# A change to a kernel

A Trainium2 kernel in Tile for eight cores. Each change is traced through the code before it is run; then its result is given, and at the end why.

## The inputs

From the reference program:

~~~python
D_MODEL = 1024
BATCH = 1
SEQ = 1024
DEPTH = 1
M_HEADS = 4
M_QK_DIM = 128
M_V_DIM = 256
M_QK = M_HEADS * M_QK_DIM
M_WIDTH = M_HEADS * M_V_DIM
M_CHUNK = 64
CONV_WIDTH = 4
A_HEADS = 8
A_HEAD_DIM = 64
A_V_DIM = 2 * A_HEAD_DIM
A_QK = A_HEADS * 2 * A_HEAD_DIM
A_WIDTH = A_HEADS * A_V_DIM
Q_BLOCK = 128
ROPE_THETA = 500000.0
ROPE_DIMS = A_HEAD_DIM // 4
EPS = 1e-6
SPLIT_SIZES = (2 * M_QK, M_WIDTH, 4 * M_HEADS, M_WIDTH, M_WIDTH, A_QK, A_QK, A_WIDTH, A_WIDTH, 2 * D_MODEL)
IN_COLS = sum(SPLIT_SIZES)
kernel_name = "hybrid_mlstm_diffattn_gated_block"
_drawn_inputs = setup_float32
def setup_float32(seed: int = 0) -> dict:
    key = jax.random.key(0)
    ks = jax.random.split(key, 16)
    f32 = jnp.float32
    nrm = lambda k, shp, s: (jax.random.normal(k, shp, f32) * s)
    x = nrm(ks[0], (BATCH, SEQ, D_MODEL), 1.0)
    pre_norm_g = 1.0 + nrm(ks[1], (DEPTH, D_MODEL), 0.02)
    w_in = nrm(ks[2], (DEPTH, D_MODEL, IN_COLS), D_MODEL ** -0.5)
    conv_w = nrm(ks[3], (DEPTH, CONV_WIDTH, 2 * M_QK), CONV_WIDTH ** -0.5)
    conv_b = nrm(ks[4], (DEPTH, 2 * M_QK), 0.02)
    f_base = jnp.linspace(3.0, 6.0, M_HEADS, dtype=f32)
    zero = jnp.zeros((M_HEADS,), f32)
    gate_base = jnp.stack([zero, f_base, zero, f_base])[None]
    gate_b = gate_base + nrm(ks[5], (DEPTH, 4, M_HEADS), 0.1)
    m_norm_g = 1.0 + nrm(ks[6], (DEPTH, M_WIDTH), 0.02)
    lambda_qk = nrm(ks[7], (DEPTH, 4, A_HEAD_DIM), 0.1)
    a_norm_g = 1.0 + nrm(ks[8], (DEPTH, A_V_DIM), 0.02)
    w_branch_m = nrm(ks[9], (DEPTH, M_WIDTH, D_MODEL), M_WIDTH ** -0.5)
    w_branch_a = nrm(ks[10], (DEPTH, A_WIDTH, D_MODEL), A_WIDTH ** -0.5)
    b_merge = nrm(ks[11], (DEPTH, 2 * D_MODEL), 0.02)
    w_out = nrm(ks[12], (DEPTH, D_MODEL, D_MODEL), D_MODEL ** -0.5)
    post_norm_g = 1.0 + nrm(ks[13], (DEPTH, D_MODEL), 0.02)
    return {"x": x, "pre_norm_g": pre_norm_g, "w_in": w_in, "conv_w": conv_w, "conv_b": conv_b,
            "gate_b": gate_b, "m_norm_g": m_norm_g, "lambda_qk": lambda_qk, "a_norm_g": a_norm_g,
            "w_branch_m": w_branch_m, "w_branch_a": w_branch_a, "b_merge": b_merge, "w_out": w_out,
            "post_norm_g": post_norm_g}
def setup_float32(seed=0):
    import zlib
    import numpy as np
    out = dict(_drawn_inputs(seed))
    spreads = {}
    factors = {'conv_b': 7.969, 'm_norm_g': 7.125, 'a_norm_g': 4.69, 'b_merge': 8.0, 'post_norm_g': 3.88}
    for name, (base, spread) in spreads.items():
        noise = np.random.default_rng([zlib.crc32(name.encode()), seed]).standard_normal(out[name].shape)
        drawn = base * np.exp(spread * noise) if base else spread * noise
        out[name] = __import__('jax').numpy.asarray(drawn.astype(out[name].dtype))
    for name, factor in factors.items():
        out[name] = (out[name] * factor).astype(out[name].dtype)
    return out
def setup_inputs():
    return {k: jnp.asarray(v).astype(jnp.bfloat16) for k, v in setup_float32(0).items()}
~~~

## The kernel

This version passes the check below.

~~~python
import numpy as np
import concourse.bass as bass
import concourse.tile as tile
from concourse import mybir
from concourse.masks import make_identity
from concourse.kernels.custom_comms.mesh import (
    tile_mesh_allgather_device,
    tile_mesh_alltoall_device,
)
F32 = mybir.dt.float32
BF = mybir.dt.bfloat16
ALU = mybir.AluOpType
ACTF = mybir.ActivationFunctionType
AX = mybir.AxisListType
GROUPS = [list(range(8))]
EPS = 1e-6
LAM_INIT = 0.2
def input_shard_spec():
    return {}
def bc(ap, axis, n):
    u = ap.unsqueeze(axis)
    shape = list(u.shape)
    shape[axis] = n
    return u.to_broadcast(shape)
def rope_tables():
    inv = 500000.0 ** (-np.arange(0, 16, 2, dtype=np.float32) / 16.0)
    ang = np.arange(1024, dtype=np.float32)[:, None] * inv[None, :]
    cs = np.stack([np.cos(ang), np.sin(ang)], axis=1).astype(np.float32)
    return np.ascontiguousarray(cs.reshape(8, 128, 2, 8).transpose(1, 2, 0, 3))
def kernel(tc, ins, outs):
    nc = tc.nc
    V, S, G, T, SY = nc.vector, nc.scalar, nc.gpsimd, nc.tensor, nc.sync
    out = outs[0]
    pid = nc.partition_id()
    x, w_in = ins["x"], ins["w_in"]
    head = pid // 2
    rope_dram = nc.inline_tensor(rope_tables(), name="rope_tab")
    mw_dram = nc.dram_tensor("mw_rows", [2, 2, 8, 128], BF)
    with (
        tc.sbuf_pool(name="const", bufs=1) as cp,
        tc.sbuf_pool(name="work", bufs=2) as wp,
        tc.psum_pool(name="ps", bufs=1) as pp,
    ):
        def mm(name="mm"):
            return pp.tile([128, 512], F32, name=name, tag="mm", bufs=2)
        def tpt():
            return pp.tile([128, 1024], BF, name="tp", tag="tp", bufs=1)
        xt = cp.tile([128, 8, 1024], BF, name="xt", tag="xt")
        xr = x[0].rearrange("(t p) d -> p t d", p=128)
        wTq = cp.tile([128, 8, 2, 128], BF, name="wTq", tag="wTq")
        wTg = cp.tile([128, 8, 2, 128], BF, name="wTg")
        wN = cp.tile([128, 8, 912], BF, name="wN", tag="wN")
        wN1, wN2 = wN[:, :, 0:400], wN[:, :, 400:912]
        def wcol(off, n=128):
            return w_in[0, :, bass.ds(off, n)].rearrange("(k p) c -> p k c", p=128)
        gcol_b = cp.tile([128, 8], BF, name="gcol_b")
        cw_b = cp.tile([128, 2, 4], BF, name="cw_b")
        cb_r = cp.tile([1, 2, 128], BF, name="cb_r")
        rope = cp.tile([128, 2, 8, 8], F32, name="rope")
        gb_b = cp.tile([128, 4], BF, name="gb_b")
        bm_b = cp.tile([128, 2], BF, name="bm_b")
        ng_b = cp.tile([128, 2], BF, name="ng_b")
        lqk_b = cp.tile([128, 4, 64], BF, name="lqk_b")
        xo = cp.tile([128, 1024], BF, name="xo")
        pg_b = cp.tile([128, 1024], BF, name="pg_b")
        SY.dma_start(out=xt[:, 0, :], in_=xr[:, 0, :])
        S.dma_start(out=xt[:, 1, :], in_=xr[:, 1, :])
        SY.dma_start(out=xt[:, 2:4, :], in_=xr[:, 2:4, :])
        SY.dma_start(out=wTq[:, :, 0, :], in_=wcol(head * 128))
        SY.dma_start(out=wTq[:, :, 1, :], in_=wcol(512 + head * 128))
        S.dma_start(out=gcol_b[:], in_=ins["pre_norm_g"][0].rearrange("(k p) -> p k", p=128))
        SY.dma_start(out=xt[:, 4:6, :], in_=xr[:, 4:6, :])
        SY.dma_start(out=xt[:, 6:8, :], in_=xr[:, 6:8, :])
        for b in range(3):
            SY.dma_start(out=wN1[:, :, b * 128:(b + 1) * 128], in_=wcol(4112 + 1024 * b + pid * 128))
        SY.dma_start(out=wN1[:, :, 384:400], in_=w_in[0, :, 2048:2064].rearrange("(k p) c -> p k c", p=128))
        for i in range(2):
            SY.dma_start(out=cw_b[:, i, :],
                         in_=ins["conv_w"][0, :, bass.ds(512 * i + head * 128, 128)].rearrange("j c -> c j"))
            SY.dma_start(out=cb_r[:, i, :], in_=ins["conv_b"][0:1, bass.ds(512 * i + head * 128, 128)])
        SY.dma_start(out=gb_b[:], in_=ins["gate_b"][0:1, :, bass.ds(head, 1)].rearrange("o g h -> o (g h)").to_broadcast([128, 4]))
        SY.dma_start(out=rope[:], in_=rope_dram[:])
        for b, off in enumerate((1024, 2064, 3088, 7184)):
            SY.dma_start(out=wN2[:, :, b * 128:(b + 1) * 128], in_=wcol(off + pid * 128))
        SY.dma_start(out=lqk_b[:], in_=ins["lambda_qk"][0:1].rearrange("o a b -> o (a b)").to_broadcast([128, 256]))
        for b in range(2):
            SY.dma_start(out=wTg[:, :, b, :], in_=wcol(8208 + 1024 * b + pid * 128))
        for i in range(2):
            SY.dma_start(out=bm_b[:, i:i + 1],
                         in_=ins["b_merge"][0:1, bass.ds(1024 * i + pid * 128, 128)].rearrange("o c -> c o"))
        SY.dma_start(out=ng_b[:, 0:1], in_=ins["m_norm_g"][0:1, bass.ds(pid * 128, 128)].rearrange("o c -> c o"))
        SY.dma_start(out=ng_b[:, 1:2], in_=ins["a_norm_g"][0:1, :].rearrange("o c -> c o"))
        w_ba = cp.tile([128, 8, 1024], BF, name="w_ba", tag="xt")
        SY.dma_start(out=w_ba[:], in_=ins["w_branch_a"][0].rearrange("(k p) c -> p k c", p=128))
        SY.dma_start(out=xo[:], in_=x[0, bass.ds(pid * 128, 128), :])
        SY.dma_start(out=pg_b[:], in_=ins["post_norm_g"][0:1, :].to_broadcast([128, 1024]))
        ident = cp.tile([128, 128], BF, name="ident")
        make_identity(nc, ident[:])
        mhalf = cp.tile([128, 8], F32, name="mhalf")
        V.memset(mhalf[:], -0.5)
        identf = cp.tile([128, 128], F32, name="identf")
        V.tensor_copy(identf[:], ident[:])
        onesf = cp.tile([128, 128], F32, name="onesf")
        V.memset(onesf[:], 1.0)
        onesb = cp.tile([128, 512], BF, name="onesb")
        V.memset(onesb[:], 1.0)
        tri = cp.tile([128, 2, 128], BF, name="tri")
        V.memset(tri[:], 0.0)
        for d in range(2):
            G.affine_select(out=tri[:, d, :], in_=tri[:, d, :], compare_op=ALU.is_ge, fill=-1.0e30, base=0,
                            pattern=[[1 if d == 0 else -1, 128]], channel_multiplier=-1 if d == 0 else 1)
        gcol = cp.tile([128, 8], F32, name="gcol")
        V.tensor_copy(gcol[:], gcol_b[:])
        ssq = cp.tile([128, 8], F32, name="ssq")
        var = cp.tile([128, 8], F32, name="var")
        rst = cp.tile([128, 8], F32, name="rst")
        xnT = cp.tile([128, 8, 1024], BF, name="xnT", tag="xnT")
        def xnorm(t):
            junk = wp.tile([128, 1024], BF, name="junk", tag="jb", bufs=2)
            if t % 2 == 1:
                S.activation(junk[:], xt[:, t, :], ACTF.Square, scale=1.0 / 32, accum_out=ssq[:, t:t + 1])
            else:
                V.scalar_tensor_tensor(junk[:], xt[:, t, :], 1.0 / 1024, xt[:, t, :], ALU.mult, ALU.mult,
                                       accum_out=ssq[:, t:t + 1])
            V.tensor_scalar(var[:, t:t + 1], ssq[:, t:t + 1], EPS, None, ALU.add)
            G.tensor_tensor(rst[:, t:t + 1], var[:, t:t + 1], mhalf[:, 0:1], ALU.pow)
            V.tensor_scalar(xt[:, t, :], xt[:, t, :], rst[:, t:t + 1], None, ALU.mult)
        def xtrans(hf):
            for k in range(8):
                tp = pp.tile([128, 4, 128], BF, name="tpx", tag="S", bufs=2)
                for t in range(4):
                    T.transpose(tp[:, t, :], xt[:, hf * 4 + t, k * 128:(k + 1) * 128], ident[:])
                dst = xnT[:, k, hf * 512:(hf + 1) * 512]
                src = tp[:].rearrange("p t s -> p (t s)")
                if k % 2 == 0:
                    S.activation(dst, src, ACTF.Copy, scale=gcol[:, k:k + 1])
                else:
                    V.tensor_scalar(dst, src, gcol[:, k:k + 1], None, ALU.mult)
        qk2 = cp.tile([128, 2, 1024], BF, name="qk2", tag="qk2")
        qpad = cp.tile([128, 2, 1028], BF, name="qpad", tag="qpad")
        V.memset(qpad[:, :, 0:2], 0.0)
        V.memset(qpad[:, :, 1026:1028], 0.0)
        def proj_T(w, b, hf):
            ps = mm()
            for k in range(8):
                T.matmul(ps[:], w[:, k, b, :], xnT[:, k, hf * 512:(hf + 1) * 512], start=(k == 0), stop=(k == 7))
            return ps
        for hf in range(2):
            for t in range(4):
                xnorm(hf * 4 + t)
            xtrans(hf)
            for i in range(2):
                ps = proj_T(wTq, i, hf)
                S.copy(qpad[:, i, 2 + hf * 512:2 + (hf + 1) * 512], ps[:])
        cw = cp.tile([128, 2, 4], F32, name="cw")
        V.tensor_copy(cw[:], cw_b[:])
        cdg = cp.tile([128, 2, 4, 128], BF, name="cdg", tag="cdg")
        for i in range(2):
            for j in range(4):
                V.tensor_scalar(cdg[:, i, j, :], ident[:], cw[:, i, j:j + 1], None, ALU.mult)
        aqk = cp.tile([128, 8, 2, 128], BF, name="aqk", tag="aqk")
        av = cp.tile([128, 8, 129], BF, name="av")
        V.memset(av[:, :, 128:129], 1.0)
        gn = cp.tile([128, 8, 4], F32, name="gn")
        gb = cp.tile([128, 4], F32, name="gb")
        V.tensor_copy(gb[:], gb_b[:])
        for t in range(8):
            ps = mm()
            for k in range(8):
                T.matmul(ps[:, 0:400], xnT[:, k, t * 128:(t + 1) * 128], wN1[:, k, :], start=(k == 0), stop=(k == 7))
            S.copy(aqk[:, t].rearrange("p b c -> p (b c)"), ps[:, 0:256])
            V.tensor_copy(av[:, t, 0:128], ps[:, 256:384])
            V.tensor_tensor(gn[:, t, :].unsqueeze(2), ps[:, 384:400].rearrange("p (g h) -> p g h", h=4)[:, :, bass.ds(head, 1)],
                            gb[:].unsqueeze(2), ALU.add)
        fg = gn[:, :, 1:4:2]
        ga_ = cp.tile([128, 8, 2], F32, name="ga_")
        V.scalar_tensor_tensor(ga_[:], fg, -1.0, fg, ALU.mult, ALU.max)
        S.activation(ga_[:], ga_[:], ACTF.Exp, scale=-1.0)
        S.activation(ga_[:], ga_[:], ACTF.Ln, bias=1.0)
        g4 = cp.tile([128, 4, 8], F32, name="g4")
        V.scalar_tensor_tensor(g4[:, 0:2, :].rearrange("p d t -> p t d"), fg, 0.0, ga_[:], ALU.min, ALU.subtract)
        V.tensor_copy(g4[:, 2:4, :].rearrange("p d t -> p t d"), gn[:, :, 0:4:2])
        psq = pp.tile([128, 512], F32, name="psq", tag="po", bufs=1)
        for q in range(4):
            T.transpose(psq[0:8, q * 128:(q + 1) * 128], g4[:, q, :], identf[:])
        g8 = cp.tile([8, 4, 128], F32, name="g8")
        V.tensor_copy(g8[:], psq[0:8, :].rearrange("p (q s) -> p q s", q=4))
        zz = cp.tile([8, 128], F32, name="zz")
        V.memset(zz[:], 0.0)
        F8 = cp.tile([8, 2, 128], F32, name="F8")
        u8 = cp.tile([8, 2, 128], F32, name="u8")
        cm8 = cp.tile([8, 2, 128], F32, name="cm8")
        rev = slice(None, None, -1)
        V.tensor_tensor_scan(F8[:, 0, :], g8[:, 0, :], zz[:], 0.0, ALU.add, ALU.add)
        V.tensor_tensor_scan(F8[:, 1, rev], g8[:, 1, rev], zz[:], 0.0, ALU.add, ALU.add)
        V.tensor_tensor(u8[:], g8[:, 2:4, :], F8[:], ALU.subtract)
        V.tensor_tensor_scan(cm8[:, 0, :], u8[:, 0, :], zz[:], -3.0e38, ALU.max, ALU.add)
        V.tensor_tensor_scan(cm8[:, 1, rev], u8[:, 1, rev], zz[:], -3.0e38, ALU.max, ALU.add)
        ac = cp.tile([8, 4], F32, name="ac")
        V.tensor_copy(ac[:, 0:1], F8[:, 0, 127:128])
        V.tensor_copy(ac[:, 1:2], F8[:, 1, 0:1])
        V.tensor_tensor(ac[:, 2:3], ac[:, 0:1], cm8[:, 0, 127:128], ALU.add)
        V.tensor_tensor(ac[:, 3:4], ac[:, 1:2], cm8[:, 1, 0:1], ALU.add)
        psr = pp.tile([128, 512], F32, name="psr", tag="po", bufs=1)
        for q in range(4):
            T.matmul(psr[0:1, q * 8:(q + 1) * 8], ac[:, q:q + 1], identf[0:8, 0:8], start=True, stop=True)
        row = cp.tile([1, 4, 9], F32, name="row")
        V.memset(row[:], 0.0)
        V.tensor_copy(row[:, 0:2, 0:8], psr[0:1, 0:16].rearrange("p (d t) -> p d t", d=2))
        gm = cp.tile([1, 16], F32, name="gm")
        V.tensor_copy(gm[:], psr[0:1, 16:32])
        V.tensor_tensor_scan(row[:, 2, 1:9], row[:, 0, 0:8], gm[:, 0:8], 0.0, ALU.add, ALU.max)
        V.tensor_tensor_scan(row[:, 3, 7::-1], row[:, 1, 7::-1], gm[:, 15:7:-1], 0.0, ALU.add, ALU.max)
        psb = pp.tile([128, 512], F32, name="psb", tag="po", bufs=1)
        T.matmul(psb[:, 0:36], onesf[0:1, :], row[:].rearrange("p q t -> p (q t)"), start=True, stop=True)
        T.matmul(psb[0:8, 64:65], row[:, 2, 0:8], onesf[0:1, 0:1], start=True, stop=True)
        T.matmul(psb[0:8, 65:66], row[:, 3, 1:9], onesf[0:1, 0:1], start=True, stop=True)
        bcst = cp.tile([128, 4, 9], F32, name="bcst")
        V.tensor_copy(bcst[:], psb[:, 0:36].rearrange("p (q t) -> p q t", q=4))
        ms8 = cp.tile([8, 2], F32, name="ms8")
        V.tensor_copy(ms8[:], psb[0:8, 64:66])
        A_bc = bcst[:, 0:2, 0:8]
        mst = cp.tile([128, 2, 8], F32, name="mst")
        men = cp.tile([128, 2, 8], F32, name="men")
        V.tensor_copy(mst[:, 0, :], bcst[:, 2, 0:8])
        V.tensor_copy(mst[:, 1, :], bcst[:, 3, 1:9])
        V.tensor_copy(men[:, 0, :], bcst[:, 2, 1:9])
        V.tensor_copy(men[:, 1, :], bcst[:, 3, 0:8])
        M8 = cp.tile([8, 2, 128], BF, name="M8")
        W8f = cp.tile([8, 2, 128], F32, name="W8f")
        sc = 0.25 * 128 ** -0.5
        for d in range(2):
            V.tensor_scalar(M8[:, d, :], cm8[:, d, :], ms8[:, d:d + 1], -1.0, ALU.max, ALU.mult)
            S.activation(W8f[:, d, :], M8[:, d, :], ACTF.Exp, bias=ms8[:, d:d + 1])
        SY.dma_start(out=mw_dram[0].rearrange("d t s -> t d s"), in_=M8[:])
        Mb = cp.tile([128, 2, 8, 128], BF, name="Mb", tag="wTq")
        SY.dma_start(out=Mb[:].rearrange("p d t s -> p (d t s)"),
                     in_=mw_dram[0].rearrange("d t s -> (d t s)").unsqueeze(0).to_broadcast([128, 2048]))
        W8 = cp.tile([8, 2, 128], BF, name="W8")
        V.tensor_scalar(W8[:], W8f[:], sc, None, ALU.mult)
        SY.dma_start(out=mw_dram[1].rearrange("d t s -> t d s"), in_=W8[:])
        Wb = cp.tile([128, 2, 8, 128], BF, name="Wb", tag="Wb")
        SY.dma_start(out=Wb[:].rearrange("p d t s -> p (d t s)"),
                     in_=mw_dram[1].rearrange("d t s -> (d t s)").unsqueeze(0).to_broadcast([128, 2048]))
        FM8 = cp.tile([8, 2, 128], F32, name="FM8")
        V.tensor_tensor(FM8[:], F8[:], M8[:], ALU.subtract)
        psn = pp.tile([128, 512], F32, name="psn", tag="po", bufs=1)
        for d in range(2):
            T.transpose(psn[:, d * 8:(d + 1) * 8], u8[:, d, :], identf[0:8, 0:8])
            T.transpose(psn[:, 16 + d * 8:24 + d * 8], FM8[:, d, :], identf[0:8, 0:8])
        un = cp.tile([128, 2, 8], F32, name="un")
        V.tensor_copy(un[:], psn[:, 0:16].rearrange("p (d t) -> p d t", d=2))
        guard = cp.tile([128, 8, 2], F32, name="guard")
        S.activation(guard[:, :, 0], psn[:, 16:24], ACTF.Exp, scale=-1.0)
        S.activation(guard[:, ::-1, 1], psn[:, 24:32], ACTF.Exp, scale=-1.0)
        am = cp.tile([128, 2, 8], F32, name="am")
        V.tensor_tensor(am[:], A_bc, men[:], ALU.subtract)
        kwt = cp.tile([128, 2, 8], F32, name="kwt")
        V.tensor_tensor(kwt[:], am[:], un[:], ALU.add)
        S.activation(kwt[:], kwt[:], ACTF.Exp)
        dec = cp.tile([128, 2, 8], F32, name="dec")
        V.tensor_tensor(dec[:], am[:], mst[:], ALU.add)
        S.activation(dec[:], dec[:], ACTF.Exp)
        qkT = cp.tile([128, 2, 1024], BF, name="qkT", tag="qkT")
        for hf in range(2):
            ts_ = slice(hf * 4, hf * 4 + 4)
            cosb = bc(rope[:, 0, ts_, :], 2, 4)
            sinb = bc(rope[:, 1, ts_, :], 2, 4)
            qv = aqk[:, ts_].rearrange("p t b (c d) -> p t (b c) d", c=2)
            x1, x2 = qv[:, :, :, 0:8], qv[:, :, :, 8:16]
            r1 = wp.tile([128, 4, 4, 8], F32, name="r1")
            r2 = wp.tile([128, 4, 4, 8], F32, name="r2")
            r3 = wp.tile([128, 4, 4, 8], F32, name="r3")
            r4 = wp.tile([128, 4, 4, 8], F32, name="r4")
            V.tensor_tensor(r1[:], x1, cosb, ALU.mult)
            G.tensor_tensor(r2[:], x2, sinb, ALU.mult)
            V.tensor_tensor(r3[:], x2, cosb, ALU.mult)
            G.tensor_tensor(r4[:], x1, sinb, ALU.mult)
            V.tensor_tensor(x1, r1[:], r2[:], ALU.subtract)
            V.tensor_tensor(x2, r3[:], r4[:], ALU.add)
            for i in range(2):
                tp = tpt()
                for t in range(4):
                    T.transpose(tp[:, t * 128:(t + 1) * 128], aqk[:, hf * 4 + t, i, :], ident[:])
                V.tensor_copy(qkT[:, i, hf * 512:(hf + 1) * 512], tp[:, 0:512])
        def conv(i, hf):
            ps = mm("cv")
            for j in range(4):
                T.matmul(ps[:], cdg[:, i, j, :], qpad[:, i, hf * 512 + j:hf * 512 + j + 512], start=(j == 0), stop=False)
            T.matmul(ps[:], cb_r[:, i, :], onesb[0:1, :], start=False, stop=True)
            th = wp.tile([128, 512], F32, name="th", tag="b2", bufs=3)
            S.activation(th[:], ps[:], ACTF.Tanh, scale=0.5)
            V.scalar_tensor_tensor(qk2[:, i, hf * 512:(hf + 1) * 512], th[:], 1.0, ps[:], ALU.add, ALU.mult)
        mv = cp.tile([128, 8, 129], BF, name="mv")
        V.memset(mv[:, :, 128:129], 1.0)
        def mproj(g):
            ps = mm("mv")
            for t in range(4):
                for k in range(8):
                    T.matmul(ps[:, t * 128:(t + 1) * 128], xnT[:, k, (g * 4 + t) * 128:(g * 4 + t + 1) * 128], wN2[:, k, 0:128],
                             start=(k == 0), stop=(k == 7))
            V.tensor_copy(mv[:, g * 4:g * 4 + 4, 0:128], ps[:].rearrange("p (t c) -> p t c", t=4))
        conv(0, 0)
        conv(0, 1)
        mproj(0)
        conv(1, 0)
        mproj(1)
        conv(1, 1)
        qs, kT = qk2[:, 0, :], qk2[:, 1, :]
        lp = cp.tile([128, 2, 64], F32, name="lp")
        V.tensor_tensor(lp[:], lqk_b[:, 0:4:2, :], lqk_b[:, 1:4:2, :], ALU.mult)
        ls = cp.tile([128, 2], F32, name="ls")
        V.tensor_reduce(ls[:], lp[:], axis=AX.X, op=ALU.add)
        le = cp.tile([128, 2], F32, name="le")
        S.activation(le[:], ls[:], ACTF.Exp)
        neglam = cp.tile([128, 1], F32, name="neglam")
        V.scalar_tensor_tensor(neglam[:], le[:, 1:2], -LAM_INIT, le[:, 0:1], ALU.add, ALU.subtract)
        ngc = cp.tile([128, 2], F32, name="ngc")
        V.tensor_scalar(ngc[:, 0:1], ng_b[:, 0:1], 0.25, None, ALU.mult)
        V.tensor_scalar(ngc[:, 1:2], ng_b[:, 1:2], 0.5 * (1.0 - LAM_INIT), None, ALU.mult)
        Eb = cp.tile([128, 2, 8, 128], BF, name="Eb", tag="Eb")
        qw = cp.tile([128, 2, 8, 128], BF, name="qw")
        SD = cp.tile([128, 2, 8, 128], BF, name="SD", tag="qpad")
        kn = cp.tile([128, 8, 128], BF, name="kn", tag="kn")
        kw = cp.tile([128, 2, 8, 128], BF, name="kw")
        tp = tpt()
        for t in range(8):
            T.transpose(tp[:, t * 128:(t + 1) * 128], kT[:, t * 128:(t + 1) * 128], ident[:])
        V.tensor_copy(kn[:].rearrange("p t s -> p (t s)"), tp[:])
        for d in range(2):
            V.tensor_tensor(Mb[:, d], Mb[:, d], bc(tri[:, d, :], 1, 8), ALU.add)
        ST = cp.tile([128, 1024], BF, name="ST", tag="aqk")
        for hf in range(2):
            ps = mm("st")
            for t in range(4):
                tt = hf * 4 + t
                T.matmul(ps[:, t * 128:(t + 1) * 128], kT[:, tt * 128:(tt + 1) * 128], qs[:, tt * 128:(tt + 1) * 128],
                         start=True, stop=True)
            V.tensor_scalar(ST[:, hf * 512:(hf + 1) * 512], ps[:], sc, None, ALU.mult)
        for d in range(2):
            for t in range(8):
                S.activation(Eb[:, d, t, :], Mb[:, d, t, :], ACTF.Exp, bias=un[:, d, t:t + 1])
            V.tensor_tensor(SD[:, d].rearrange("p t s -> p (t s)"), ST[:], Eb[:, d].rearrange("p t s -> p (t s)"), ALU.mult)
        for d in range(2):
            V.tensor_tensor(qw[:, d].rearrange("p t s -> p (t s)"), qs, Wb[:, d].rearrange("p t s -> p (t s)"), ALU.mult)
        for step in range(7):
            for d in range(2):
                c = step if d == 0 else 7 - step
                V.tensor_scalar(kw[:, d, c, :], kn[:, c, :], kwt[:, d, c:c + 1], None, ALU.mult)
        Cb = cp.tile([128, 2, 8, 129], BF, name="Cb", tag="qk2")
        hm = cp.tile([128, 8, 128], F32, name="hm", tag="Eb")
        hg = cp.tile([128, 8, 128], BF, name="hg", tag="kn")
        hx = cp.tile([128, 8, 65], F32, name="hx")
        hxb = hx[:].bitcast(BF)
        def scan_step(step):
            pn = pp.tile([128, 2, 129], F32, name="pn", tag="tp", bufs=1)
            cs = (step, 7 - step)
            for d in range(2):
                c = cs[d]
                T.matmul(pn[:, d, 0:129], SD[:, d, c, :], mv[:, c, :], start=True, stop=(step == 0))
                if step > 0:
                    T.matmul(pn[:, d, 0:129], qw[:, d, c, :], Cb[:, d, c, :], start=False, stop=True)
            if step < 7:
                pc = mm("pc")
                for d in range(2):
                    c = cs[d]
                    T.matmul(pc[:, d * 129:d * 129 + 129], kw[:, d, c, :], mv[:, c, :], start=True, stop=True)
                for d in range(2):
                    c = cs[d]
                    cn = c + 1 if d == 0 else c - 1
                    if step == 0:
                        V.tensor_copy(Cb[:, d, cn, :], pc[:, d * 129:d * 129 + 129])
                    else:
                        V.scalar_tensor_tensor(Cb[:, d, cn, :], Cb[:, d, c, :], dec[:, d, c:c + 1],
                                               pc[:, d * 129:d * 129 + 129], ALU.mult, ALU.add)
            dn = wp.tile([128, 2], F32, name="dn")
            da = wp.tile([128, 2], F32, name="da")
            V.tensor_copy(da[:], pn[:, :, 128])
            V.scalar_tensor_tensor(dn[:], da[:], -1.0, da[:], ALU.mult, ALU.max)
            V.tensor_tensor(dn[:], dn[:], guard[:, step, :], ALU.max)
            V.reciprocal(dn[:], dn[:])
            for d in range(2):
                c = cs[d]
                if step < 4:
                    S.activation(hm[:, c, :], pn[:, d, 0:128], ACTF.Copy, scale=dn[:, d:d + 1])
                else:
                    V.scalar_tensor_tensor(hm[:, c, :], pn[:, d, 0:128], dn[:, d:d + 1], hm[:, c, :], ALU.mult, ALU.add)
                    jk = wp.tile([128, 128], F32, name="jk")
                    S.activation(jk[:], hm[:, c, :], ACTF.Square, scale=1.0 / 16, accum_out=hx[:, c, 64:65])
                    V.tensor_tensor(hg[:, c, :], hm[:, c, :], gzz[:, c, 0, :], ALU.mult)
        oall = cp.tile([128, 8, 128], F32, name="oall")
        ossq = cp.tile([128, 8], F32, name="ossq")
        rall = cp.tile([128, 8, 2], F32, name="rall")
        PTs = [wp.tile([128, 8, 2, 512], BF, name=f"PT{hf}", tag="PT", bufs=2) for hf in range(2)]
        def scores(hf, k):
            Sp = pp.tile([128, 2, 512], F32, name="Sp", tag="S", bufs=2)
            for c in range(2):
                T.matmul(Sp[:, c, :], qkT[c * 64:(c + 1) * 64, 1, k * 128:(k + 1) * 128],
                         qkT[c * 64:(c + 1) * 64, 0, hf * 512:(hf + 1) * 512], start=True, stop=True)
            S.activation(PTs[hf][:, k].rearrange("p c s -> p (c s)"), Sp[:].rearrange("p c s -> p (c s)"),
                         ACTF.Exp, scale=0.125)
        orst = cp.tile([128, 8], F32, name="orst")
        hb = cp.tile([128, 8, 128], BF, name="hb", tag="hb")
        hbT = cp.tile([128, 8, 128], BF, name="hbT", tag="hbT")
        def onorm(t):
            V.tensor_scalar(orst[:, t:t + 1], ossq[:, t:t + 1], EPS, None, ALU.add)
            G.tensor_tensor(orst[:, t:t + 1], orst[:, t:t + 1], mhalf[:, 0:1], ALU.pow)
            V.scalar_tensor_tensor(hb[:, t, :], oall[:, t, :], orst[:, t:t + 1], gzz[:, t, 1, :], ALU.mult, ALU.mult)
        def otrans(hf):
            tp = tpt()
            for t in range(4):
                T.transpose(tp[:, t * 128:(t + 1) * 128], hb[:, hf * 4 + t, :], ident[:])
            V.tensor_scalar(hbT[:, hf * 4:hf * 4 + 4, :].rearrange("p t s -> p (t s)"), tp[:, 0:512], ngc[:, 1:2], None, ALU.mult)
        def pv(t):
            PT, q = PTs[t // 4], t % 4
            po = pp.tile([128, 2, 129], F32, name="po", tag="po" if t < 4 else "S", bufs=1 if t < 4 else 2)
            for c in range(2):
                for k in range(8):
                    T.matmul(po[:, c, :], PT[:, k, c, q * 128:(q + 1) * 128], av[:, k, :], start=(k == 0), stop=(k == 7))
            V.reciprocal(rall[:, t, :], po[:, :, 128])
            cf = wp.tile([128, 1], F32, name="cf")
            V.tensor_tensor(cf[:], rall[:, t, 1:2], neglam[:], ALU.mult)
            o0 = wp.tile([128, 128], F32, name="o0")
            V.tensor_scalar(o0[:], po[:, 0, 0:128], rall[:, t, 0:1], None, ALU.mult)
            V.scalar_tensor_tensor(oall[:, t, :], po[:, 1, 0:128], cf[:, 0:1], o0[:], ALU.mult, ALU.add)
            jk = wp.tile([128, 128], F32, name="jk")
            S.activation(jk[:], oall[:, t, :], ACTF.Square, scale=128 ** -0.5, accum_out=ossq[:, t:t + 1])
            onorm(t)
        tzo = cp.tile([128, 8, 128], BF, name="tzo")
        gzz = cp.tile([128, 8, 2, 128], BF, name="gzz")
        def gates_z(t):
            ps = mm("oz")
            for k in range(8):
                T.matmul(ps[:, 0:384], xnT[:, k, t * 128:(t + 1) * 128], wN2[:, k, 128:512], start=(k == 0), stop=(k == 7))
            S.activation(tzo[:, t, :], ps[:, 0:128], ACTF.Tanh, scale=0.5)
            tz = wp.tile([128, 256], BF, name="tz")
            S.activation(tz[:], ps[:, 128:384], ACTF.Tanh, scale=0.5)
            V.scalar_tensor_tensor(gzz[:, t].rearrange("p b c -> p (b c)"), tz[:], 1.0, ps[:, 128:384], ALU.add, ALU.mult)
            V.scalar_tensor_tensor(gzz[:, t, 0, :], tzo[:, t, :], 1.0, gzz[:, t, 0, :], ALU.add, ALU.mult)
        for t in range(8):
            gates_z(t)
            scores(0, t)
            scan_step(t)
        w_bm = cp.tile([128, 8, 1024], BF, name="w_bm", tag="wN")
        SY.dma_start(out=w_bm[:], in_=ins["w_branch_m"][0].rearrange("(k p) c -> p k c", p=128))
        tp = tpt()
        for t in (3, 4, 2, 5, 1, 6, 0, 7):
            T.transpose(tp[:, t * 128:(t + 1) * 128], hg[:, t, :], ident[:])
        V.tensor_scalar(hxb[:, :, 0:128], tp[:].rearrange("p (t s) -> p t s", t=8), ngc[:, 0:1], None, ALU.mult)
        haR = cp.tile([128, 8, 65], F32, name="haR")
        tile_mesh_alltoall_device(tc, haR[:], hx[:], replica_groups=GROUPS, stream="ha")
        for q in range(4):
            scores(1, 2 * q)
            scores(1, 2 * q + 1)
            pv(q)
        otrans(0)
        for q in range(4):
            pv(4 + q)
        okm = cp.tile([128, 16], F32, name="okm")
        rflat = rall[:].rearrange("p t c -> p (t c)")
        V.tensor_scalar(okm[:], rflat, 2.0 ** -60, None, ALU.is_ge)
        okj = cp.tile([128, 16], F32, name="okj")
        okc = cp.tile([128, 1], F32, name="okc")
        V.scalar_tensor_tensor(okj[:], rflat, 2.0 ** 60, okm[:], ALU.is_le, ALU.mult, accum_out=okc[:])
        psk = pp.tile([128, 512], F32, name="psk", tag="po", bufs=1)
        T.matmul(psk[0:1, 0:1], okc[:], onesf[:, 0:1], start=True, stop=True)
        oki = cp.tile([1, 1], mybir.dt.int32, name="oki")
        V.tensor_copy(oki[:], psk[0:1, 0:1])
        bmh = cp.tile([128, 2], F32, name="bmh")
        V.tensor_scalar(bmh[:], bm_b[:], 0.5, None, ALU.mult)
        gT = cp.tile([128, 2, 8, 128], BF, name="gT")
        for i in range(2):
            for hf in range(2):
                ps = proj_T(wTg, i, hf)
                S.activation(gT[:, i, hf * 4:hf * 4 + 4, :].rearrange("p t s -> p (t s)"), ps[:], ACTF.Tanh,
                             scale=0.5, bias=bmh[:, i:i + 1])
            V.tensor_scalar(gT[:, i].rearrange("p t s -> p (t s)"), gT[:, i].rearrange("p t s -> p (t s)"),
                            0.5, 0.5, ALU.mult, ALU.add)
        w_o = cp.tile([128, 8, 1024], BF, name="w_o", tag="xnT")
        SY.dma_start(out=w_o[:], in_=ins["w_out"][0].rearrange("(k p) c -> p k c", p=128))
        gR = cp.tile([128, 2, 8, 128], BF, name="gR", tag="aqk")
        for i in (0, 1):
            tile_mesh_alltoall_device(tc, gR[:, i], gT[:, i], replica_groups=GROUPS, stream=f"g{i}")
        ya = cp.tile([128, 8, 128], F32, name="ya", tag="qk2")
        yT = cp.tile([128, 8, 128], BF, name="yT")
        mtot = cp.tile([128, 4], F32, name="mtot")
        V.tensor_tensor(mtot[:], haR[:, 0:8:2, 64], haR[:, 1:8:2, 64], ALU.add)
        mrst = cp.tile([128, 4], F32, name="mrst")
        V.tensor_scalar(mtot[:], mtot[:], EPS, None, ALU.add)
        G.tensor_tensor(mrst[:], mtot[:], mhalf[:, 0:4], ALU.pow)
        mdg = cp.tile([128, 4, 128], BF, name="mdg", tag="cdg")
        for h in range(4):
            V.tensor_scalar(mdg[:, h, :], ident[:], mrst[:, h:h + 1], None, ALU.mult)
        pm = pp.tile([128, 4, 128], F32, name="pm", tag="tp", bufs=1)
        T.matmul(pm[:], onesb[:, 0:128], mdg[:], start=True, stop=True)
        haN = cp.tile([128, 8, 128], BF, name="haN", tag="Wb")
        haRb = haR[:].bitcast(BF)
        for h in range(2):
            V.tensor_tensor(haN[:, h * 4:h * 4 + 4, :].rearrange("p (h b) s -> p h b s", b=2),
                            haRb[:, h * 4:h * 4 + 4, 0:128].rearrange("p (h b) s -> p h b s", b=2),
                            bc(pm[:, h * 2:h * 2 + 2, :], 2, 2), ALU.mult)
        def branch_m(hf):
            ps = mm("pa")
            for m in range(4):
                mi = hf * 4 + m
                for k in range(8):
                    T.matmul(ps[:, m * 128:(m + 1) * 128], w_bm[:, k, mi * 128:(mi + 1) * 128], haN[:, k, :],
                             start=(k == 0), stop=(k == 7))
            V.tensor_tensor(ya[:, hf * 4:hf * 4 + 4, :].rearrange("p t s -> p (t s)"), ps[:], gR[:, 0, hf * 4:hf * 4 + 4, :].rearrange("p t s -> p (t s)"), ALU.mult)
        otrans(1)
        branch_m(0)
        okv = nc.values_load(oki[0:1, 0:1], min_val=0, max_val=2048)
        with tc.If(okv < 2048):
            for t in range(8):
                fb = wp.tile([128, 4, 1024], BF, name="fb", tag="PT", bufs=2)
                nm = wp.tile([128, 2], F32, name="nm", bufs=1)
                sm = wp.tile([128, 2], F32, name="sm", bufs=1)
                for c in range(2):
                    Sf = pp.tile([128, 1024], F32, name="Sf", tag="S", bufs=2)
                    for h2 in range(2):
                        T.matmul(Sf[:, h2 * 512:(h2 + 1) * 512],
                                 qkT[c * 64:(c + 1) * 64, 0, t * 128:(t + 1) * 128],
                                 qkT[c * 64:(c + 1) * 64, 1, h2 * 512:(h2 + 1) * 512], start=True, stop=True)
                    mx = wp.tile([128, 1], F32, name="mx", bufs=1)
                    V.tensor_reduce(mx[:], Sf[:], axis=AX.X, op=ALU.max)
                    V.tensor_scalar(nm[:, c:c + 1], mx[:], -0.125, None, ALU.mult)
                    S.activation(fb[:, c, :], Sf[:], ACTF.Exp, scale=0.125, bias=nm[:, c:c + 1], accum_out=sm[:, c:c + 1])
                rc = wp.tile([128, 2], F32, name="rc", bufs=1)
                V.reciprocal(rc[:], sm[:])
                cf = wp.tile([128, 1], F32, name="cf2", bufs=1)
                V.scalar_tensor_tensor(cf[:], sm[:, 0:1], neglam[:, 0:1], rc[:, 1:2], ALU.mult, ALU.mult)
                V.scalar_tensor_tensor(fb[:, 2, :], fb[:, 1, :], cf[:, 0:1], fb[:, 0, :], ALU.mult, ALU.add)
                tp = tpt()
                for k in range(8):
                    T.transpose(tp[:, k * 128:(k + 1) * 128], fb[:, 2, k * 128:(k + 1) * 128], ident[:])
                V.tensor_copy(fb[:, 3, :], tp[:])
                po = pp.tile([128, 2, 129], F32, name="pof", tag="po", bufs=1)
                for k in range(8):
                    T.matmul(po[:, 0, 0:128], fb[:, 3, k * 128:(k + 1) * 128], av[:, k, 0:128], start=(k == 0), stop=(k == 7))
                S.activation(oall[:, t, :], po[:, 0, 0:128], ACTF.Copy, scale=rc[:, 0:1])
                jk = wp.tile([128, 128], F32, name="jkf", bufs=1)
                S.activation(jk[:], oall[:, t, :], ACTF.Square, scale=128 ** -0.5, accum_out=ossq[:, t:t + 1])
                onorm(t)
            otrans(0)
            otrans(1)
        hbR = cp.tile([128, 8, 128], BF, name="hbR")
        tile_mesh_alltoall_device(tc, hbR[:], hbT[:], replica_groups=GROUPS, stream="hb")
        branch_m(1)
        for hf in range(2):
            ps = mm("pb")
            for m in range(4):
                mi = hf * 4 + m
                for k in range(8):
                    T.matmul(ps[:, m * 128:(m + 1) * 128], w_ba[:, k, mi * 128:(mi + 1) * 128], hbR[:, k, :],
                             start=(k == 0), stop=(k == 7))
            yt = wp.tile([128, 512], F32, name="yt", tag="b2", bufs=3)
            V.tensor_tensor(yt[:], ps[:],
                            gR[:, 1, hf * 4:hf * 4 + 4, :].rearrange("p t s -> p (t s)"), ALU.mult)
            V.tensor_tensor(yT[:, hf * 4:hf * 4 + 4, :].rearrange("p t s -> p (t s)"), yt[:],
                            ya[:, hf * 4:hf * 4 + 4, :].rearrange("p t s -> p (t s)"), ALU.add)
        fss = cp.tile([128, 2], F32, name="fss")
        po2 = []
        for n in range(2):
            ps = mm("pout")
            po2.append(ps)
            for k in range(8):
                T.matmul(ps[:], yT[:, k, :], w_o[:, k, n * 512:(n + 1) * 512], start=(k == 0), stop=(k == 7))
            jk2 = wp.tile([128, 512], F32, name="jk2", tag="b2", bufs=3)
            S.activation(jk2[:], ps[:], ACTF.Square, accum_out=fss[:, n:n + 1])
        fv = cp.tile([128, 1], F32, name="fv")
        V.tensor_tensor(fv[:], fss[:, 0:1], fss[:, 1:2], ALU.add)
        V.tensor_scalar(fv[:], fv[:], 1.0 / 1024, EPS, ALU.mult, ALU.add)
        fr = cp.tile([128, 1], F32, name="fr")
        G.tensor_tensor(fr[:], fv[:], mhalf[:, 0:1], ALU.pow)
        yo = cp.tile([128, 2, 512], BF, name="yo")
        every = cp.tile([128, 2, 8, 512], BF, name="every", tag="xt")
        outr = out[0].rearrange("(r p) c -> p r c", p=128)
        for n in range(2):
            yf = wp.tile([128, 512], F32, name="yf", tag="b2", bufs=3)
            V.scalar_tensor_tensor(yf[:], po2[n][:], fr[:, 0:1], pg_b[:, n * 512:(n + 1) * 512], ALU.mult, ALU.mult)
            V.tensor_tensor(yo[:, n, :], yf[:], xo[:, n * 512:(n + 1) * 512], ALU.add)
            tile_mesh_allgather_device(tc, every[:, n], yo[:, n], "R p f -> S p R f", replica_groups=GROUPS)
            SY.dma_start(out=outr[:, :, n * 512:(n + 1) * 512], in_=every[:, n])
~~~

## The check

Each version is built for the chip and then run in the instruction-level simulator with its race detector on. The run must end, and the outputs must be finite and agree with the reference within bounds. A version can fail by a data race, a semaphore race, a deadlock, NaN or inf, wrong values, a read of memory that it has not written, or a refusal by the build. The simulator fills memory that was never written with NaN and refuses most reads of bytes that still belong to an earlier tile. Tile gives a tile its slot at its first write; tiles of one tag take their slots in the order in which the code first writes them, while other ready work may be reordered; a deadlock over slots is found when the kernel is built. The race detector takes semaphore waits and drains, with what follows from them, as order. Queue order serves between TensorE's matmuls and transposes, except in the row-tile case below; on another engine it does not order a compute instruction's write after an earlier compute instruction's read, whatever the distance. It also counts as data races, when nothing orders them, two engines on one PSUM bank and 32-partition quadrant, reads included; two matmuls from different row tiles of one tiling mode into one bank and quadrant; and two Pool instructions in which different Q7 cores both read or both write the same 16 partitions, the cores being counted from each operand's start partition. A wait on an engine's compute instruction covers its earlier compute instructions. Most reads of SBUF or PSUM bytes last written under another tensor's name are refused, padding included.

## Change 1, to the kernel above

~~~diff
--- before.py
+++ after.py
@@ -3,10 +3,8 @@
 import concourse.tile as tile
 from concourse import mybir
 from concourse.masks import make_identity
-from concourse.kernels.custom_comms.mesh import (
-    tile_mesh_allgather_device,
-    tile_mesh_alltoall_device,
-)
+from concourse.kernels.custom_comms.mesh import tile_mesh_alltoall_device
+from concourse.replica_groups import get_cc_xor_peer_info
 F32 = mybir.dt.float32
 BF = mybir.dt.bfloat16
 ALU = mybir.AluOpType
@@ -92,6 +90,8 @@
         SY.dma_start(out=ng_b[:, 1:2], in_=ins["a_norm_g"][0:1, :].rearrange("o c -> c o"))
         w_ba = cp.tile([128, 8, 1024], BF, name="w_ba", tag="xt")
         SY.dma_start(out=w_ba[:], in_=ins["w_branch_a"][0].rearrange("(k p) c -> p k c", p=128))
+        w_bm = cp.tile([128, 8, 1024], BF, name="w_bm")
+        SY.dma_start(out=w_bm[:], in_=ins["w_branch_m"][0].rearrange("(k p) c -> p k c", p=128))
         SY.dma_start(out=xo[:], in_=x[0, bass.ds(pid * 128, 128), :])
         SY.dma_start(out=pg_b[:], in_=ins["post_norm_g"][0:1, :].to_broadcast([128, 1024]))
         ident = cp.tile([128, 128], BF, name="ident")
@@ -116,7 +116,7 @@
         rst = cp.tile([128, 8], F32, name="rst")
         xnT = cp.tile([128, 8, 1024], BF, name="xnT", tag="xnT")
         def xnorm(t):
-            junk = wp.tile([128, 1024], BF, name="junk", tag="jb", bufs=2)
+            junk = wp.tile([128, 1024], BF, name="junk", tag="b2", bufs=3)
             if t % 2 == 1:
                 S.activation(junk[:], xt[:, t, :], ACTF.Square, scale=1.0 / 32, accum_out=ssq[:, t:t + 1])
             else:
@@ -183,7 +183,7 @@
         psq = pp.tile([128, 512], F32, name="psq", tag="po", bufs=1)
         for q in range(4):
             T.transpose(psq[0:8, q * 128:(q + 1) * 128], g4[:, q, :], identf[:])
-        g8 = cp.tile([8, 4, 128], F32, name="g8")
+        g8 = cp.tile([8, 4, 128], F32, name="g8", tag="g8")
         V.tensor_copy(g8[:], psq[0:8, :].rearrange("p (q s) -> p q s", q=4))
         zz = cp.tile([8, 128], F32, name="zz")
         V.memset(zz[:], 0.0)
@@ -346,11 +346,11 @@
         for step in range(7):
             for d in range(2):
                 c = step if d == 0 else 7 - step
-                V.tensor_scalar(kw[:, d, c, :], kn[:, c, :], kwt[:, d, c:c + 1], None, ALU.mult)
+                (V if d == 0 else G).tensor_scalar(kw[:, d, c, :], kn[:, c, :], kwt[:, d, c:c + 1], None, ALU.mult)
         Cb = cp.tile([128, 2, 8, 129], BF, name="Cb", tag="qk2")
         hm = cp.tile([128, 8, 128], F32, name="hm", tag="Eb")
         hg = cp.tile([128, 8, 128], BF, name="hg", tag="kn")
-        hx = cp.tile([128, 8, 65], F32, name="hx")
+        hx = cp.tile([128, 8, 65], F32, name="hx", tag="hx")
         hxb = hx[:].bitcast(BF)
         def scan_step(step):
             pn = pp.tile([128, 2, 129], F32, name="pn", tag="tp", bufs=1)
@@ -440,9 +440,12 @@
         for t in range(8):
             gates_z(t)
             scores(0, t)
-            scan_step(t)
-        w_bm = cp.tile([128, 8, 1024], BF, name="w_bm", tag="wN")
-        SY.dma_start(out=w_bm[:], in_=ins["w_branch_m"][0].rearrange("(k p) c -> p k c", p=128))
+            if t >= 2:
+                scan_step(t - 2)
+        scan_step(6)
+        scan_step(7)
+        w_o = cp.tile([128, 8, 1024], BF, name="w_o", tag="wN")
+        SY.dma_start(out=w_o[:], in_=ins["w_out"][0].rearrange("(k p) c -> p k c", p=128))
         tp = tpt()
         for t in (3, 4, 2, 5, 1, 6, 0, 7):
             T.transpose(tp[:, t * 128:(t + 1) * 128], hg[:, t, :], ident[:])
@@ -476,13 +479,11 @@
                              scale=0.5, bias=bmh[:, i:i + 1])
             V.tensor_scalar(gT[:, i].rearrange("p t s -> p (t s)"), gT[:, i].rearrange("p t s -> p (t s)"),
                             0.5, 0.5, ALU.mult, ALU.add)
-        w_o = cp.tile([128, 8, 1024], BF, name="w_o", tag="xnT")
-        SY.dma_start(out=w_o[:], in_=ins["w_out"][0].rearrange("(k p) c -> p k c", p=128))
         gR = cp.tile([128, 2, 8, 128], BF, name="gR", tag="aqk")
         for i in (0, 1):
             tile_mesh_alltoall_device(tc, gR[:, i], gT[:, i], replica_groups=GROUPS, stream=f"g{i}")
         ya = cp.tile([128, 8, 128], F32, name="ya", tag="qk2")
-        yT = cp.tile([128, 8, 128], BF, name="yT")
+        yT = cp.tile([128, 8, 128], BF, name="yT", tag="g8")
         mtot = cp.tile([128, 4], F32, name="mtot")
         V.tensor_tensor(mtot[:], haR[:, 0:8:2, 64], haR[:, 1:8:2, 64], ALU.add)
         mrst = cp.tile([128, 4], F32, name="mrst")
@@ -559,25 +560,36 @@
             V.tensor_tensor(yT[:, hf * 4:hf * 4 + 4, :].rearrange("p t s -> p (t s)"), yt[:],
                             ya[:, hf * 4:hf * 4 + 4, :].rearrange("p t s -> p (t s)"), ALU.add)
         fss = cp.tile([128, 2], F32, name="fss")
-        po2 = []
+        psg = cp.tile([128, 2, 512], F32, name="psg", tag="kw")
         for n in range(2):
             ps = mm("pout")
-            po2.append(ps)
             for k in range(8):
                 T.matmul(ps[:], yT[:, k, :], w_o[:, k, n * 512:(n + 1) * 512], start=(k == 0), stop=(k == 7))
             jk2 = wp.tile([128, 512], F32, name="jk2", tag="b2", bufs=3)
-            S.activation(jk2[:], ps[:], ACTF.Square, accum_out=fss[:, n:n + 1])
+            S.activation(jk2[:], ps[:], ACTF.Square, scale=1.0 / 32, accum_out=fss[:, n:n + 1])
+            V.tensor_tensor(psg[:, n, :], ps[:], pg_b[:, n * 512:(n + 1) * 512], ALU.mult)
         fv = cp.tile([128, 1], F32, name="fv")
-        V.tensor_tensor(fv[:], fss[:, 0:1], fss[:, 1:2], ALU.add)
-        V.tensor_scalar(fv[:], fv[:], 1.0 / 1024, EPS, ALU.mult, ALU.add)
+        V.scalar_tensor_tensor(fv[:], fss[:, 0:1], EPS, fss[:, 1:2], ALU.add, ALU.add)
         fr = cp.tile([128, 1], F32, name="fr")
         G.tensor_tensor(fr[:], fv[:], mhalf[:, 0:1], ALU.pow)
-        yo = cp.tile([128, 2, 512], BF, name="yo")
+        yo = cp.tile([128, 2, 512], BF, name="yo", tag="hx")
         every = cp.tile([128, 2, 8, 512], BF, name="every", tag="xt")
         outr = out[0].rearrange("(r p) c -> p r c", p=128)
         for n in range(2):
-            yf = wp.tile([128, 512], F32, name="yf", tag="b2", bufs=3)
-            V.scalar_tensor_tensor(yf[:], po2[n][:], fr[:, 0:1], pg_b[:, n * 512:(n + 1) * 512], ALU.mult, ALU.mult)
-            V.tensor_tensor(yo[:, n, :], yf[:], xo[:, n * 512:(n + 1) * 512], ALU.add)
-            tile_mesh_allgather_device(tc, every[:, n], yo[:, n], "R p f -> S p R f", replica_groups=GROUPS)
-            SY.dma_start(out=outr[:, :, n * 512:(n + 1) * 512], in_=every[:, n])
+            V.scalar_tensor_tensor(yo[:, n, :], psg[:, n, :], fr[:, 0:1], xo[:, n * 512:(n + 1) * 512], ALU.mult, ALU.add)
+        with tc.collective(replica_groups=GROUPS, shared_outs=[every[:]], sems=2, stream="fin") as cc:
+            for arm in tc.SwitchCoreId([mybir.EngineType.Pool], n=128):
+                r = arm.logical % 8
+                if r != 0:
+                    peer = get_cc_xor_peer_info(arm.logical, r)
+                    for n in range(2):
+                        cc.remote_dma(every[:, n, r, :], yo[:, n, :], remote_sem=cc.sems[n], pid=peer.peer_pid,
+                                      routing_id=peer.peer_routing_id, dma_engine_mask=peer.peer_dma_mask)
+                else:
+                    cc.wait_entry_barrier(synchronizes=[every[:]])
+                    total = sum(bin(get_cc_xor_peer_info(arm.logical ^ q, q).peer_dma_mask).count("1") for q in range(1, 8))
+                    for n in range(2):
+                        cc.wait_inc(cc.sems[n], total, acquire=[every[:, n]])
+        for n in range(2):
+            SY.dma_start(out=outr[:, 0, n * 512:(n + 1) * 512], in_=yo[:, n])
+            SY.dma_start(out=outr[:, 1:8, n * 512:(n + 1) * 512], in_=every[:, n, 1:8])
~~~

### Trace

1. The hunks in order.
 - Imports: the all-gather helper goes and `get_cc_xor_peer_info` comes in.
 - `w_bm` gets its own slot of 16384 bytes per partition and an early load on SY.
 - `junk` moves to tag "b2" with 3 buffers.
 - `g8` gets tag "g8"; `hx` gets tag "hx".
 - Direction 1 of `kw` moves to Pool.
 - `scan_step` trails the gates by two trips.
 - `w_o` takes tag "wN" instead of "xnT".
 - `yT` takes tag "g8".
 - `psg` takes tag "kw"; the final norm is refactored; `yo` takes tag "hx".
 - The all-gather becomes a hand-written collective on Pool with two semaphores, followed by four output DMAs.

2. Space. Growth is 16384 for `w_bm`, minus 4096 for "jb", 2048 for `yT` and 2048 for `yo`: net 8192. The const pool adds up to about 159360 bytes with 32-byte padding. The work pool holds PT 32768, b2 6144, r1–r4 4096, and jk, o0, tz, jkf with the small tiles about 3900, about 46900 in all. The total is about 206300 against about 208 KiB. It fits by roughly 6.5 KiB. Scratch inside the mesh helper is not printed, and its all-gather use has gone. PSUM is mm 2, tp 1, S 4, po 1, so 8 banks, as before.

3. `w_bm` early. It is written by a SY DMA that follows `w_ba`, whose slot waits for the `xt` readers. Does anything that frees `xt` wait for a later SY DMA? `xtrans` needs `gcol_b`, `ident` and `xt`, all issued earlier. No cycle forms here, and `branch_m` still reads a loaded tile of the same shape.

4. `junk` in "b2". 1024 bf16 is 2048 bytes, equal to `th` at 512 F32. The eight `junk` tiles are written first, then `th`, `yt`, `jk2`. Each `junk` has only its writer, so its slot frees at once.

5. `kw` on Pool. Operands are `kn` and `kwt` in SBUF, output SBUF bf16, so the PSUM ban on Pool is not touched. All operands start at partition 0, so each Q7 core keeps its own 16 partitions. `scan_step` reads `kw[:, 1, c, :]` on TensorE, and Tile tracks that dependency.

6. The scan delay. Trip t=0 runs gates and scores only; t=2 runs step 0; t=7 runs step 5; steps 6 and 7 follow the loop. Does a step read `gzz` too early? Step 4 reads c=4 and c=3 after `gates_z(6)`; step 7 reads c=7 and c=0 after `gates_z(7)`. The gates are further ahead than before. In tag "tp" the order is pn(0)…pn(7), then `tp`, matching code order with one buffer. Each `pn` is drained in its own step, so nothing waits on a later tile.

7. `w_o` in "wN". `wN` is last read by `gates_z(7)`, which reads `wN2`; the DMA to `w_o` is written after it. `w_o` is 16384 bytes and the slot is sized to that maximum. `xnT` stays live for `proj_T(wTg, ...)`, and nothing now displaces it.

8. `yT`, `psg`, `yo`. `g8` is last read by the scans and `u8`, far ahead of `yT`; both are 2048 bytes. `kw` and `psg` are both 4096 bytes, and `kw` is finished after step 6. `hx` is 2080 bytes and is consumed by the first all-to-all; `yo` needs 2048. All parts read later are written first under the new names.

9. Final norm. Square with `scale=1.0 / 32` gives the sum over 1024, so `fv` is (fss0 + EPS) + fss1: the old mean plus EPS. `psg = ps * pg_b`, then `psg * fr + xo`, equals the old product up to rounding order. The `psg` product takes one PSUM input. The S and V reads of one bank are serialized by Tile.

10. The collective. In an arm with `r = arm.logical % 8`, a nonzero r calls `get_cc_xor_peer_info(arm.logical, r)`. By its name this is the core at logical XOR r, and the receiver's use `arm.logical ^ q, q` agrees. For logical 1 that is 0; for 5, 5^5=0; for 7, 0; for logical 13, 8. So every nonzero core sends only to rank 0 of its group. Destination `every[:, n, r, :]` is slot r on rank 0. Two sends by seven cores fill slots 1 to 7 there.

11. Rank 0 waits for the entry barrier, then for `total` on each of `cc.sems[0]` and `cc.sems[1]`. The total sums the mask bits of all seven senders, and each n has its own semaphore, so one half cannot stand in for the other. How a sender holds back until rank 0 has freed the slot is inside `tc.collective`, not printed. On rank 0, output block 0 is its own `yo` and block q is rank q's rows: the correct order.

12. What do ranks 1 to 7 hold in `every`? No peer sends to them, and no local instruction writes `every`. The closing DMAs stand outside the switch: `SY.dma_start(out=outr[:, 1:8, n * 512:(n + 1) * 512], in_=every[:, n, 1:8])` runs on every core. `every` has tag "xt", whose bytes were last written as `w_ba` by the weight load. On rank 3 the DMA with n=0 therefore reads slots 1 to 7 carrying `w_ba` data. `shared_outs=[every[:]]` can give the tile its slot for Tile, but it writes no byte on rank 3. Under the stated rule, most reads of bytes last written under another tensor's name are refused.

13. Could a guard close this? The output loop has no rank test, and the nonzero arms contain neither a wait nor a local copy. Even if the read were allowed, ranks 1 to 7 would place their own rows in block 0 and weights in the rest, wrong wherever those outputs are compared. The Trainium skill does not say which cores are compared, nor whether declaring a shared output claims its bytes.

14. Weighing. Space, tags, scan order and norm arithmetic hold. The stale read of `every[:, n, 1:8]` on seven cores is on every schedule and precedes any comparison of values. The forecast is a refused read of an earlier tile's bytes, with doubt left for the unseen effect of `shared_outs` and for a check that uses rank 0 only.

Verdict before the run: it reads memory that it has not written, or goes out of bounds (chance of passing: 30 in 100).

### Result

The version read memory that it had not written, or went out of bounds.

~~~text
concourse.bass_interp.WorkerFailure: Worker process crashed during simulation: 2 (exit code 1), 3 (exit code 1), 5 (exit code 1), 7 (exit code 1)
Worker 2 raised RuntimeError: Attempt to read data for sbuf tensor every_2069 (id: 258) accessed memory that's potentially conflicting with
- w_ba_153 (line 91, id: 20)
(The other workers' errors are in this exception's `raised`, and on stderr.)
~~~

## Why change 1 failed

Another version passed the same check. Against the failing version:

~~~diff
--- before.py
+++ after.py
@@ -578,7 +578,7 @@
         for n in range(2):
             V.scalar_tensor_tensor(yo[:, n, :], psg[:, n, :], fr[:, 0:1], xo[:, n * 512:(n + 1) * 512], ALU.mult, ALU.add)
         with tc.collective(replica_groups=GROUPS, shared_outs=[every[:]], sems=2, stream="fin") as cc:
-            for arm in tc.SwitchCoreId([mybir.EngineType.Pool], n=128):
+            for arm in tc.SwitchCoreId([mybir.EngineType.Pool, mybir.EngineType.SP], n=128):
                 r = arm.logical % 8
                 if r != 0:
                     peer = get_cc_xor_peer_info(arm.logical, r)
@@ -589,7 +589,7 @@
                     cc.wait_entry_barrier(synchronizes=[every[:]])
                     total = sum(bin(get_cc_xor_peer_info(arm.logical ^ q, q).peer_dma_mask).count("1") for q in range(1, 8))
                     for n in range(2):
+                        SY.dma_start(out=outr[:, 0, n * 512:(n + 1) * 512], in_=yo[:, n])
+                    for n in range(2):
                         cc.wait_inc(cc.sems[n], total, acquire=[every[:, n]])
-        for n in range(2):
-            SY.dma_start(out=outr[:, 0, n * 512:(n + 1) * 512], in_=yo[:, n])
-            SY.dma_start(out=outr[:, 1:8, n * 512:(n + 1) * 512], in_=every[:, n, 1:8])
+                        SY.dma_start(out=outr[:, 1:8, n * 512:(n + 1) * 512], in_=every[:, n, 1:8])
~~~

The message names the pair: `every_2069` was read on worker 2 over bytes of `w_ba_153`. `every` has tag "xt", whose slot last held `w_ba`.

In the collective each core with r = 1 to 7 sends its two `yo` halves into `every[:, n, r, :]` on the peer at `arm.logical` XOR r, which is rank 0 of its group. Nothing fills `every` on ranks 1 to 7, and no local instruction writes it there. Yet `in_=every[:, n, 1:8]` stands after the switch and runs on every core. The counts announced in rank 0's arm do not help: on the other ranks the join pads the count, so the wait is met and no data comes with it. The DMA then reads branch weights. The check gives the rule that the message applies: most reads of bytes still belonging to an earlier tile are refused.

The repair adds `mybir.EngineType.SP` to the switch and moves both output DMAs into the `r == 0` arm, where `acquire=[every[:, n]]` covers the read. That cures it, because the other ranks no longer read `every` at all.

On a chip (not run) ranks 1 to 7 would copy weights into their own `outr`. Since the passing version leaves `outr` unwritten there, harm depends on whether anyone uses those copies, which is not printed.

The trace in hindsight. The forecast was right. Step 12 decided it: no peer sends to ranks 1 to 7, while the closing DMA runs on every core over `w_ba` bytes, the pair the message prints.

Step 3 has one false phrase, "all issued earlier": `make_identity(nc, ident[:])` stands after the `w_bm` load. It is no later SY DMA, so the step's conclusion holds.

Recounted, step 2's 159360 and 206300 stand. Steps 10 and 12 stand: seven senders, two halves each. Step 11 is wrong that rank 0 itself waits for `total`: `cc.wait_inc` only announces the count and holds no engine, and it is the later reads of `every[:, n]` that wait for it. The order on rank 0 is still kept. The message prints four workers, 2, 3, 5 and 7; the code puts all seven on the same path.

The result settles the doubt in steps 13 and 14: `shared_outs=[every[:]]` did not claim the bytes, and the refusal came whichever cores are compared. Step 13's other fault, weights in those outputs, is absent from the passing version.

To carry over. When an all-gather becomes a gather to one rank, check that every reader of the gathered tile is confined to the receiving rank: a read after the core switch runs on all cores, and on the others it finds whatever the slot held before.
